# A change to a kernel

A Trainium2 kernel in Tile. Each change is traced through the code before it is run; then its result is given, and at the end why.

## The inputs

From the reference program:

~~~python
D_MODEL = 1024
BATCH = 1
SEQ = 1024
DEPTH = 2
GRID_W = 64
CTX_LEN = 256
HEAD_DIM = 64
A_Q_HEADS = 4
A_KV_HEADS = 2
B_Q_HEADS = 4
B_KV_HEADS = 2
WINDOW = 128
Q_BLOCK = 128
LRU_WIDTH = 512
LRU_BLOCKS = 8
CONV_W = 4
CONV_LEFT = CONV_W // 2
LRU_C = 8.0
D_FF = 4 * D_MODEL
ROPE_BASE = 10000.0
EPS = 1e-6
NEG_INF = -1e30
A_Q = A_Q_HEADS * HEAD_DIM
A_KV = A_KV_HEADS * HEAD_DIM
B_Q = B_Q_HEADS * HEAD_DIM
B_KV = B_KV_HEADS * HEAD_DIM
IN_WIDTHS = (A_Q, A_KV, A_KV, B_Q, B_KV, B_KV, LRU_WIDTH, LRU_WIDTH)
IN_WIDTH = sum(IN_WIDTHS)
MIX_WIDTH = A_Q + B_Q + LRU_WIDTH
kernel_name = 'hybrid_headgroup_diffusion_block'
_drawn_inputs = setup_inputs
def setup_inputs(seed: int = 0) -> dict:
    key = jax.random.key(seed)
    ks = jax.random.split(key, 24)
    def nrm(k, shape, scale):
        return jax.random.normal(k, shape, jnp.float32) * scale
    def gain(k, shape):
        return 1.0 + 0.05 * jax.random.normal(k, shape, jnp.float32)
    hb = LRU_WIDTH // LRU_BLOCKS
    s = jax.random.uniform(ks[19], (DEPTH, 2, LRU_WIDTH), jnp.float32, 0.9, 0.999) ** (1.0 / LRU_C)
    return {
        'x': nrm(ks[0], (BATCH, SEQ, D_MODEL), 1.0),
        'c': nrm(ks[1], (BATCH, D_MODEL), 1.0),
        'ctx': nrm(ks[2], (BATCH, CTX_LEN, D_MODEL), 1.0),
        'c_ctx': nrm(ks[3], (D_MODEL,), 1.0),
        'w_mod': nrm(ks[4], (DEPTH, D_MODEL, 6 * D_MODEL), 0.5 * D_MODEL ** -0.5),
        'b_mod': nrm(ks[5], (DEPTH, 6 * D_MODEL), 0.01),
        'g_pre_mix': gain(ks[6], (DEPTH, D_MODEL)),
        'g_post_mix': gain(ks[7], (DEPTH, D_MODEL)),
        'g_pre_mlp': gain(ks[8], (DEPTH, D_MODEL)),
        'g_post_mlp': gain(ks[9], (DEPTH, D_MODEL)),
        'w_in': nrm(ks[10], (DEPTH, D_MODEL, IN_WIDTH), D_MODEL ** -0.5),
        'g_q_a': gain(ks[11], (DEPTH, HEAD_DIM)),
        'g_k_a': gain(ks[12], (DEPTH, HEAD_DIM)),
        'sink_b': nrm(ks[13], (DEPTH, B_Q_HEADS), 0.5),
        'conv_w': nrm(ks[14], (DEPTH, CONV_W, LRU_WIDTH), CONV_W ** -0.5),
        'conv_b': nrm(ks[15], (DEPTH, LRU_WIDTH), 0.01),
        'lru_w_a': nrm(ks[16], (DEPTH, 2, LRU_BLOCKS, hb, hb), hb ** -0.5),
        'lru_b_a': nrm(ks[17], (DEPTH, 2, LRU_WIDTH), 0.01),
        'lru_w_i': nrm(ks[18], (DEPTH, 2, LRU_BLOCKS, hb, hb), hb ** -0.5),
        'lru_b_i': nrm(ks[20], (DEPTH, 2, LRU_WIDTH), 0.01),
        'lru_lambda': jnp.log(s) - jnp.log1p(-s),
        'w_out': nrm(ks[21], (DEPTH, MIX_WIDTH, D_MODEL), MIX_WIDTH ** -0.5),
        'w_mlp_in': nrm(ks[22], (DEPTH, D_MODEL, D_FF), D_MODEL ** -0.5),
        'w_mlp_out': nrm(ks[23], (DEPTH, D_FF, D_MODEL), D_FF ** -0.5),
    }
def setup_inputs(seed=0):
    import zlib
    import numpy as np
    out = dict(_drawn_inputs(seed))
    spreads = {}
    factors = {'g_post_mix': 2.797,
     'g_post_mlp': 2.69,
     'g_q_a': 8.0,
     'g_k_a': 8.0,
     'sink_b': 64.0,
     'conv_b': 3.991,
     'lru_b_a': 39.116,
     'lru_b_i': 8.0}
    for name, (base, spread) in spreads.items():
        noise = np.random.default_rng([zlib.crc32(name.encode()), seed]).standard_normal(out[name].shape)
        drawn = base * np.exp(spread * noise) if base else spread * noise
        out[name] = __import__('jax').numpy.asarray(drawn.astype(out[name].dtype))
    for name, factor in factors.items():
        out[name] = (out[name] * factor).astype(out[name].dtype)
    return out
~~~

## The kernel

This version passes the check below. Parts that the changes do not touch are left out, as marked.

~~~python
from contextlib import ExitStack
import numpy as np
import concourse.bass as bass
import concourse.tile as tile
from concourse import mybir
from concourse._compat import with_exitstack
F32 = mybir.dt.float32
F32R = mybir.dt.float32r
AF = mybir.ActivationFunctionType
ALU = mybir.AluOpType
AX = mybir.AxisListType
PSUM = bass.MemoryType.PSUM
DRAM = bass.MemoryType.DRAM
P = 128
DM = 1024
SEQ = 1024
CTX = 256
DEPTH = 2
KD = DM // P
DFF = 4096
NFF = DFF // P
GRID_W = 64
HD = 64
ROPE_BASE = 10000.0
EPS = 1e-6
NEG = -1e30
LN_HALF = float(np.log(0.5))
J = 4
QKC = ((6, "kb", False, 0), (4, "b0", False, 0), (5, "b1", False, 0),
       (2, "ka", True, 1), (0, "a0", True, 0), (1, "a1", True, 0))
XGR = (8, 9, 12, 10, 13, 11, 14, 15)
AHEAD = {"in": 2, "v": 2, "out": 2, "w1": 1, "w2": 1}
LO_DVE = ("in", "v")
SQ_POOL = (2, 5, 7)
PRE_POOL = (2, 4, 6)
TOK = (512, 512, 256)
CT = 2
XR0, GR0 = 8, 12
SHUF = [(i + 16) % 32 for i in range(32)]
@with_exitstack
def tile_hybrid_backbone(ctx: ExitStack, tc: tile.TileContext, x, ctxt, cc, w_mod, b_mod, gains,
                         w_in, w_v, gqk, sink, conv, lruw, lrub, lam, w_out, w1, w2,
                         cos, sin, bmask, ident, blk, sel, out):
    nc = tc.nc
    const = ctx.enter_context(tc.tile_pool(name="const", bufs=1))
    dram = ctx.enter_context(tc.tile_pool(name="scratch", bufs=1, space=DRAM))
    upool = ctx.enter_context(tc.tile_pool(name="u", bufs=49))
    cpool = ctx.enter_context(tc.tile_pool(name="c", bufs=24))
    ppool = ctx.enter_context(tc.tile_pool(name="p", bufs=19))
    rawp = ctx.enter_context(tc.tile_pool(name="raw", bufs=3))
    wsp = ctx.enter_context(tc.tile_pool(name="wsp", bufs=3))
    small = ctx.enter_context(tc.tile_pool(name="small", bufs=2))
    ps_mm = ctx.enter_context(tc.tile_pool(name="ps_mm", bufs=3, space=PSUM))
    ps_sc = ctx.enter_context(tc.tile_pool(name="ps_sc", bufs=4, space=PSUM))
    ps_pv = ctx.enter_context(tc.tile_pool(name="ps_pv", bufs=1, space=PSUM))
    vec = nc.vector
    gp = nc.gpsimd
    mm = nc.tensor.matmul
# ... lines 59 to 62 left out
    def act(out, in_, func, **kw):
        want = tset.get(func)
        if want is not None and want != win["set"]:
            ld = nc.scalar.preload_act_table_set(want)
            for i in win["ins"]:
                tc.add_manual_dep(ld.ins, i.name, nosync, reason="table set")
            win.update(set=want, load=ld.ins, ins=[])
        r = nc.scalar.activation(out, in_, func, **kw)
        if want is not None:
            tc.add_manual_dep(r.ins, win["load"].name, nosync, reason="table set")
            win["ins"].append(r.ins)
        return r
    def weave(a, b, na=1, nb=1):
        live = [(a, na), (b, nb)]
        while live:
            for it in list(live):
                for _ in range(it[1]):
                    try:
                        next(it[0])
                    except StopIteration:
                        live.remove(it)
                        break
                    yield
    def run(g):
        for _ in g:
            pass
    def f(ap):
        return ap.bitcast(F32)
    def utile(tt, dt=F32, name="ut"):
        if tt == CT:
            return cpool.tile([P, CTX], dt, tag="c", name=name + "c")
        return upool.tile([P, 512], dt, tag="u", name=name)
    def ptile(n=512, dt=F32, name="pt"):
        return ppool.tile([P, n], dt, tag="p", name=name)
    def mmtile(n=512, name="mmt"):
        return ps_mm.tile([P, n], F32, tag="mm", name=name)
    def sctile(n=512, name="sct"):
        return ps_sc.tile([P, n], F32, tag="sc", name=name)
    def load_const(src, shape, name):
        t = const.tile(shape, F32, name=name)
        nc.sync.dma_start(out=t, in_=src)
        return t
    cc_sb = load_const(cc, [P, KD, 2], "cc_sb")
    lam_sb = load_const(lam, [P, DEPTH * 2 * 4], "lam_sb")
    H, xt0, rs0 = {}, {}, {}
    def x_in(tt, k):
        if tt == CT:
            return ctxt[:, k, :]
        return x[:, k, 512 * tt:512 * tt + 512]
    def start_x(tt):
        xt0[tt] = [utile(tt, name="xt") for k in range(KD)]
        for k in range(KD):
            nc.sync.dma_start(out=xt0[tt][k], in_=x_in(tt, k))
    start_x(2)
    start_x(0)
    bm_sb = load_const(b_mod, [P, DEPTH, 48, 2], "bm_sb")
    g_sb = load_const(gains, [P, DEPTH, 4, KD], "g_sb")
    sel_sb = load_const(sel, [P, 2], "sel_sb")
    id_sb = load_const(ident, [P, P], "id_sb")
    blk_sb = load_const(blk, [P, P], "blk_sb")
    gqk_sb = load_const(gqk, [P, DEPTH, 2], "gqk_sb")
    sink_sb = load_const(sink, [P, DEPTH, 4], "sink_sb")
# ... lines 125 to 127 left out
    kc = const.tile([P, 3], F32, name="kc")
# ... lines 129 to 132 left out
    mean_sb = const.tile([P, P], F32, name="mean_sb")
    vec.memset(mean_sb, 1.0 / DM)
    ones_sb = const.tile([P, HD], F32, name="ones_sb")
    vec.memset(ones_sb, 1.0)
    scol = const.tile([P, KD, 32], F32, name="scol")
    gp.memset(scol, 0.0)
    csig = const.tile([P, KD, 2], F32, name="csig")
    act(csig, cc_sb, AF.Tanh, scale=0.5)
# ... lines 141 to 143 left out
    sp = const.tile([P, 6, nl], F32, name="sp")
    ab, th, e, z, z2, ser = (sp[:, i, :] for i in range(6))
    vec.tensor_scalar(ab, lam_sb, -1.0, None, ALU.mult)
    vec.tensor_tensor(ab, ab, lam_sb, ALU.max)
    act(th, ab, AF.Tanh, scale=1.0 / 32.0)
# ... lines 149 to 152 left out
    for _ in range(4):
# ... lines 154 to 164 left out
    nsp = const.tile([P, DEPTH, 2, 4], F32, name="nsp")
    vec.scalar_tensor_tensor(th, ser, 2.0, th, ALU.mult, ALU.add)
    vec.tensor_scalar(nsp.rearrange("p a b c -> p (a b c)"), th, -4.0, None, ALU.mult)
    def rstd_of(ps, n):
        l = ptile(n, name="rl")
        act(l, ps, AF.Ln, bias=c_eps)
        y0 = ptile(n, name="ry0")
        act(y0, l, AF.Exp, scale=-0.5)
        vec.scalar_tensor_tensor(l, ps, EPS, y0, ALU.add, ALU.mult)
        vec.scalar_tensor_tensor(l, l, -0.5, y0, ALU.mult, ALU.mult)
        vec.scalar_tensor_tensor(y0, l, 1.5, y0, ALU.add, ALU.mult)
        return y0
    def sum_squares(tiles, n, res):
        acc = [None, None]
        for k, t in enumerate(tiles):
            s = ptile(n, name="sq")
# ... lines 181 to 189 left out
        ps = mmtile(n, "ssq")
        mm(ps, mean_sb, acc[0], start=True, stop=True)
        res.append(rstd_of(ps, n))
        yield
    for tt in (2, 0):
        rs0[tt] = []
        run(sum_squares(xt0[tt], TOK[tt], rs0[tt]))
    lrubh = const.tile([P, DEPTH, 2, 2, 4], F32, name="lrubh")
    gp.tensor_scalar(lrubh, lrub_sb, 0.5, None, ALU.mult)
    sink8 = const.tile([P, DEPTH, 4], F32, name="sink8")
    gp.tensor_scalar(sink8, sink_sb, 8.0, None, ALU.mult)
    idr_sb = const.tile([P, P], F32R, name="idr_sb")
    vec.tensor_copy(idr_sb, id_sb)
    mc = const.tile([P, 4, P], F32R, name="mc")
    gp.memset(f(mc), 0.0)
    mods = [const.tile([P, 48, 2], F32, name=f"mods{l}") for l in range(DEPTH)]
    def mod_block(l, b, early=False):
        pg = mmtile(256, "pg")
        for hf in range(2):
            if early:
                raws = [upool.tile([P, 2, 256], F32, tag="u", name="rawe") for _ in range(2)]
                for i, r in enumerate(raws):
                    nc.sync.dma_start(out=r, in_=w_mod[l, b, hf, :, 2 * i:2 * i + 2, :])
                cols = [raws[k // 2][:, k % 2, :] for k in range(4)]
            else:
                raw = rawp.tile([P, 4, 256], F32, tag="raw", name="rawm")
                nc.sync.dma_start(out=raw, in_=w_mod[l, b, hf])
                cols = [raw[:, k, :] for k in range(4)]
            for k in range(4):
                mm(pg[32 * k:32 * k + 32, :], scol[:, 4 * hf + k, :], cols[k],
                   start=(hf == 0), stop=(hf == 1), skip_group_check=True)
        rs = ptile(256, name="rs")
        act(rs, pg, AF.Copy)
        pt = mmtile(4, "ptm")
        for i in range(2):
            mm(pt[:, 2 * i:2 * i + 2], rs[:, P * i:P * i + P], sel_sb, start=True, stop=True,
               skip_group_check=True)
        vec.tensor_tensor(mods[l][:, 2 * b:2 * b + 2, :], pt.rearrange("p (a b) -> p a b", a=2),
                          bm_sb[:, l, 2 * b:2 * b + 2, :], ALU.add)
    coef = [const.tile([P, 4, KD, 2], F32, name=f"coef{l}") for l in range(DEPTH)]
    def make_coef(l, j):
        which, gi, plus = ((1, 0, 1.0), (2, 1, 0.0), (4, 2, 1.0), (5, 3, 0.0))[j]
        for s in range(2):
            vec.scalar_tensor_tensor(coef[l][:, j, :, s], mods[l][:, 8 * which:8 * which + 8, s], plus,
                                     g_sb[:, l, gi, :], ALU.add, ALU.mult)
    def co(l, j, k, tt):
        s = 1 if tt == CT else 0
        return coef[l][:, j, k, s:s + 1]
    def shift(l, which, k, tt):
        s = 1 if tt == CT else 0
        return mods[l][:, 8 * which + k, s:s + 1]
    xs = [[dram.tile([P, TOK[tt]], F32, name=f"xs{tt}_{k}") for k in range(KD)] for tt in range(3)]
    plan = []
    for l in range(DEPTH):
        plan += [("in", l, c, 0) for c, *_ in QKC]
        plan += [("in", l, c, 0) for c in XGR]
        plan += [("v", l, 0, 0), ("v", l, 1, 0)]
        plan += [("in", l, c, 1) for c, *_ in QKC]
        plan += [("out", l, n, g) for g in range(2) for n in range(KD)]
        seq = [j for j in range(NFF)] + [j for j in range(J)]
        prev = None
        for i in range(len(seq) + 1):
            if i < len(seq):
                plan.append(("w1", l, seq[i], i))
            if i:
                plan.append(("w2", l, seq[i - 1], i - 1))
    wq = {"next": 0, "dma": None}
    wt = {}
    def issue_w():
        if wq["next"] >= len(plan):
            return
        kind, l, i, _ = key = plan[wq["next"]]
# ... lines 262 to 264 left out
        raw = rawp.tile(shape, F32, tag="raw", name="raw")
        wq["dma"] = nc.sync.dma_start(out=raw, in_=src).ins
        hi = wsp.tile(shape, F32R, tag="hi", name="whi")
        act(hi, raw, AF.Copy)
        lo = wsp.tile(shape, F32R, tag="lo", name="wlo")
        (vec if kind in LO_DVE else gp).tensor_tensor(lo, raw, f(hi), ALU.subtract)
        wt[key] = (hi, lo)
    def weight(*key):
        ahead = plan.index(key) + AHEAD[key[0]]
        while wq["next"] <= min(ahead, len(plan) - 1):
            issue_w()
        return wt.pop(key)
    def late(dma):
        if wq["dma"] is not None:
            tc.add_manual_dep(dma.ins, wq["dma"].name, nosync, reason="behind the weights")
    def dense(ps, w, xin):
        hi, lo = w
        n = len(xin)
        for k in range(n):
            xh, xl = xin[k]
            mm(ps, hi[:, k, :], xh, start=(k == 0), stop=False)
            mm(ps, hi[:, k, :], xl, start=False, stop=False)
            mm(ps, lo[:, k, :], xh, start=False, stop=(k == n - 1))
    def prenorm(l, j, which, tt, xt, dst, rstd=None):
        n = TOK[tt]
        if rstd is None:
            rstd = []
            yield from sum_squares(xt, n, rstd)
        rstd = rstd[0]
        h = dst[tt] = []
        for k in range(KD):
            hi = utile(tt, F32R, "hhi")
            lo = utile(tt, F32R, "hlo")
            if k in PRE_POOL:
                gp.tensor_tensor(xt[k], xt[k], rstd, ALU.mult)
                act(xt[k], xt[k], AF.Identity, scale=co(l, j, k, tt), bias=shift(l, which, k, tt))
                act(hi, xt[k], AF.Copy)
                gp.tensor_tensor(lo, xt[k], f(hi), ALU.subtract)
            else:
                vec.scalar_tensor_tensor(xt[k], xt[k], co(l, j, k, tt), rstd, ALU.mult, ALU.mult)
                act(hi, xt[k], AF.Identity, bias=shift(l, which, k, tt))
                vec.scalar_tensor_tensor(lo, xt[k], shift(l, which, k, tt), f(hi), ALU.add, ALU.subtract)
            h.append((hi, lo))
            yield
    def postnorm(l, j, tt, y, src, dst):
        n = TOK[tt]
        rstd = []
        yield from sum_squares(y, n, rstd)
        rstd = rstd[0]
        for k in range(KD):
            xr = ptile(n, name="xres")
            late(nc.sync.dma_start(out=xr, in_=src(tt, k)))
            gp.tensor_tensor(y[k], y[k], rstd, ALU.mult)
            vec.scalar_tensor_tensor(y[k], y[k], co(l, j, k, tt), xr, ALU.mult, ALU.add)
            if dst is not None:
                nc.sync.dma_start(out=dst(tt, k), in_=y[k])
            yield
    def x_scr(tt, k):
        return xs[tt][k]
    def x_out(tt, k):
        return out[:, k, 512 * tt:512 * tt + 512]
    for b in range(8):
        mod_block(0, b, early=True)
    make_coef(0, 0)
    for tt in (2, 0):
        run(prenorm(0, 0, 0, tt, xt0[tt], H, rs0[tt]))
    def first_chain():
        start_x(1)
        yield
        yield from prenorm(0, 0, 0, 1, xt0[1], H)
    chain_last = first_chain()
    for l in range(DEPTH):
        wc = l < DEPTH - 1
        order = (2, 0, 1)
        outs = order if wc else (0, 1)
        first, last = (2, 0), (1,)
        f_out = [t for t in first if t in outs]
        qd = {(nm, tt): dram.tile([P, TOK[tt]], F32, name=f"q{nm}_{l}_{tt}")
              for nm in ("a0", "a1", "ka", "b0", "b1", "kb", "g0", "g1", "g2", "g3") for tt in range(3)}
        modq = list(range(8, 24)) if l == 0 else []
        def inproj(chunk, tts, evac, rnd=0):
            w = weight("in", l, chunk, rnd)
            for tt in tts:
                ps = mmtile(TOK[tt], "zin")
                dense(ps, w, H[tt])
                evac(tt, ps)
                yield
            if modq:
                mod_block(0, modq.pop(0))
        XR, XC, HS, GR = {}, {}, {}, {}
        def lru(c):
            w = [conv_sb[:, l, c, j:j + 1] for j in range(4)]
            cb = conv_sb[:, l, c, 4:5]
            graw = ptile(name="graw").rearrange("p (g j) -> p g j", g=4)
            gp.memset(graw, 0.0)
            for b in range(2):
                late(nc.sync.dma_start(out=graw[64 * b:64 * b + 64, :, 64 * b:64 * b + 64], in_=lruw[l, c, b]))
# ... lines 362 to 388 left out
            for d in range(2):
# ... lines 390 to 424 left out
                for tt in tts:
# ... lines 426 to 432 left out
                        h = utile(tt, name="hs")
# ... lines 434 to 436 left out
                    else:
# ... lines 438 to 440 left out
                        if tt in outs:
                            hs = HS[c, tt]
                            gp.tensor_tensor(hs, hs, h, ALU.add)
                            gp.tensor_tensor(hs, hs, GR[c, tt], ALU.mult)
                            nc.sync.dma_start(out=qd[f"g{c}", tt], in_=hs)
                    yield
        def qk_evac(nm, norm, gcol):
            def go(tt, ps):
                n = TOK[tt]
                zc = ptile(n, name="zc")
                act(zc, ps, AF.Copy)
                if norm:
                    sq = ptile(n, name="zsq")
                    act(sq, zc, AF.Square)
                    pn = sctile(n, "zn")
                    mm(pn, blk_sb, sq, start=True, stop=True)
                    rstd = rstd_of(pn, n)
                    vec.scalar_tensor_tensor(zc, zc, gqk_sb[:, l, gcol:gcol + 1], rstd, ALU.mult, ALU.mult)
                if tt != CT:
                    sh = ptile(n, name="zsh")
                    vec.stream_shuffle(sh, zc, SHUF)
                    tb = ptile(n, name="tcos")
                    late(nc.sync.dma_start(out=tb, in_=cos[:, 512 * tt:512 * tt + 512]))
                    gp.tensor_tensor(zc, zc, tb, ALU.mult)
                    tb = ptile(n, name="tsin")
                    late(nc.sync.dma_start(out=tb, in_=sin[:, 512 * tt:512 * tt + 512]))
                    gp.tensor_tensor(sh, sh, tb, ALU.mult)
                    vec.tensor_tensor(zc, zc, sh, ALU.add)
                nc.sync.dma_start(out=qd[nm, tt], in_=zc)
            return go
        def xr_evac(c):
            def go(tt, ps):
                t = utile(tt, name="xr")
                act(t, ps, AF.Copy)
                XR[c, tt] = t
            return go
        def gr_evac(c):
            def go(tt, ps):
                t = ptile(TOK[tt], name="gl")
                act(t, ps, AF.Copy)
                GR[c, tt] = t
            return go
        def qk_proj(tts, rnd, which):
            for i in which:
                chunk, nm, norm, gcol = QKC[i]
                yield from inproj(chunk, [t for t in tts if nm[0] == "k" or t in outs],
                                  qk_evac(nm, norm, gcol), rnd)
        def xg_proj(chunks):
            for c in chunks:
                if c < GR0:
                    yield from inproj(c, order, xr_evac(c - XR0))
                else:
                    yield from inproj(c, outs, gr_evac(c - GR0))
        V = {}
        def v_proj():
            wv = [weight("v", l, hf, 0) for hf in range(2)]
            for tt in order:
                for s in range(0, TOK[tt], 256):
                    vt = upool.tile([P, 2, 256], F32, tag="u", name="vt")
                    for i in range(2):
                        o = s + P * i
                        ps = mmtile(256, "vps")
                        for k in range(KD):
                            whi, wlo = wv[k // 4]
                            hh, hl = H[tt][k]
                            mm(ps, hh[:, o:o + P], whi[:, k % 4, :], start=(k == 0), stop=False)
                            mm(ps, hh[:, o:o + P], wlo[:, k % 4, :], start=False, stop=False)
                            mm(ps, hl[:, o:o + P], whi[:, k % 4, :], start=False, stop=(k == KD - 1))
                        act(vt[:, i, :], ps, AF.Copy)
                        V[tt, o // P] = vt[:, i, :]
                        yield
        feat = {tt: [None] * 8 for tt in outs}
        def split(tt, t):
            hi = utile(tt, F32R, "fhi")
            act(hi, t, AF.Copy)
            lo = utile(tt, F32R, "flo")
            gp.tensor_tensor(lo, t, f(hi), ALU.subtract)
            return hi, lo
        KS = {}
        def kstacks(br):
            for tt in order:
                n = TOK[tt]
                kf = ptile(n, name="kf")
                nc.sync.dma_start(out=kf, in_=qd["k" + br, tt])
                for g in range(2):
                    own = slice(64 * g, 64 * g + 64)
                    oth = slice(64 - 64 * g, 128 - 64 * g)
                    kh = utile(tt, F32R, "kh")
                    kl = utile(tt, F32R, "kl")
                    vec.tensor_copy(kh[own], kf[own])
                    act(kh[oth], kf[own], AF.Copy)
                    vec.tensor_tensor(kl[0:64], kf[own], f(kh[own]), ALU.subtract)
                    gp.memset(f(kl[64:65]), -1.0)
                    KS[br, g, tt] = kh, kl
                    yield
        def attend_prep(tt, g, br, slot, res):
# ... lines 537 to 541 left out
            QS, QM = [], []
# ... lines 543 to 556 left out
            mx = small.tile([P, 2, 4, 4], F32, tag="mx", name="mx")
# ... lines 558 to 594 left out
            for qc in range(nq):
                mm(pm[:, P * qc:P * qc + P], mc[:, qc, :], idr_sb, start=True, stop=True,
                   skip_group_check=True)
            for h in range(2):
                o = 64 * slot + 32 * h
                act(QM[h][64:65, :], pm[o:o + 1, :], AF.Copy)
            res.append((QS, QM))
            yield
        def attend_units(tt, g, br, res):
            QS, QM = res[0]
            n = TOK[tt]
            sinkd = br == "b"
            local = sinkd and tt != CT
            units = [(CT, 0, 0, n), (CT, 1, 0, n)]
            if tt != CT:
                for b in range(8):
                    if br == "a":
                        units.append((b // 4, b % 4, 0, n))
                    else:
# ... lines 614 to 617 left out
            pv = ps_pv.tile([P, n], F32, tag="pv", name="pv")
            pacc = [None, None]
            prob = {}
            def scores(ui):
                kt, j, q0, q1 = units[ui]
                w = q1 - q0
                kh, kl = KS[br, g, kt]
                for h in range(2):
                    ps = sctile(w, "sc")
                    mm(ps, kh[:, P * j:P * j + P], QS[h][:, q0:q1], start=True, stop=False)
                    mm(ps, kl[0:65, P * j:P * j + P], QM[h][0:65, q0:q1], start=False, stop=True)
                    pt = ptile(w, name="prob")
                    act(pt, ps, AF.Exp, scale=0.125)
                    if local and kt != CT:
                        b = 4 * kt + j
                        for qb, step in ((b - 1, 1), (b + 1, -1)):
                            o = P * (qb - 4 * tt) - q0
                            if 0 <= o < w:
                                gp.affine_select(pt[:, o:o + P], pt[:, o:o + P], pattern=[[step, P]],
                                                 compare_op=ALU.is_ge, fill=0.0, base=0,
                                                 channel_multiplier=-step)
                    prob[ui, h] = pt
            def values(ui):
                kt, j, q0, q1 = units[ui]
                vcol = (0 if br == "a" else P) + HD * g
                for h in range(2):
                    pt = prob.pop((ui, h))
                    mm(pv[64 * h:64 * h + 64, q0:q1], V[kt, j][:, vcol:vcol + HD], pt,
                       start=(ui == 0), stop=(ui == len(units) - 1), skip_group_check=True)
                    if ui == 0:
                        pacc[h] = pt
                    else:
                        (gp if h == 0 else vec).tensor_tensor(pacc[h][:, q0:q1], pacc[h][:, q0:q1], pt,
                                                              ALU.add)
            scores(0)
            yield
            for ui in range(len(units)):
                if ui + 1 < len(units):
                    scores(ui + 1)
                values(ui)
                yield
            if sinkd:
                for h in range(2):
                    ex = ptile(n, name="ex")
                    act(ex[0:1, :], f(QM[h][64:65, :]), AF.Exp, scale=-0.125,
                        bias=sink_sb[64:65, l, 2 * g + h:2 * g + h + 1])
                    vec.tensor_tensor(pacc[h][0:1, :], pacc[h][0:1, :], ex[0:1, :], ALU.add)
            den = mmtile(n, "den")
            for h in range(2):
                mm(den[64 * h:64 * h + 64, :], ones_sb, pacc[h], start=True, stop=True,
                   skip_group_check=True)
            lg = ptile(n, name="lg")
            act(lg, den, AF.Ln)
            act(lg, lg, AF.Exp, scale=-1.0)
            w_ = ptile(n, name="w_")
            vec.scalar_tensor_tensor(w_, den, -1.0, lg, ALU.mult, ALU.mult)
            vec.scalar_tensor_tensor(lg, w_, 2.0, lg, ALU.add, ALU.mult)
            vec.tensor_tensor(lg, pv, lg, ALU.mult)
            feat[tt][(0 if br == "a" else 2) + g] = split(tt, lg)
            yield
        preps = {}
        slots = {}
        def prep_gen(job):
            slots[job] = len(slots) % 2
            preps[job] = []
            yield from attend_prep(*job, slots[job], preps[job])
        def attention(jobs, nxt):
            jobs = list(jobs)
            for i, job in enumerate(jobs):
                if job not in preps:
                    yield from prep_gen(job)
                follow = jobs[i + 1] if i + 1 < len(jobs) else nxt
                u = attend_units(*job, preps[job])
                if follow is not None:
                    yield from weave(u, prep_gen(follow), 2, 1)
                else:
                    yield from u
        H2 = {}
        def out_proj(grp, gi):
            for tt in grp:
                for c in range(4):
                    t = ptile(TOK[tt], name="fc")
                    nc.sync.dma_start(out=t, in_=qd[f"g{c}", tt])
                    feat[tt][4 + c] = split(tt, t)
                    yield
            Y[gi] = {tt: [] for tt in grp}
            for nchunk in range(KD):
                w = weight("out", l, nchunk, gi)
                for tt in grp:
                    ps = mmtile(TOK[tt], "yps")
                    dense(ps, w, feat[tt])
                    y = utile(tt, name="y")
                    act(y, ps, AF.Copy)
                    Y[gi][tt].append(y)
                    yield
        def mid_chain(grp, gi):
            for tt in grp:
                src = x_in if l == 0 else x_scr
                yield from postnorm(l, 1, tt, Y[gi][tt], src, x_scr)
                yield from prenorm(l, 2, 3, tt, Y[gi][tt], H2)
        Y = {}
        run(weave(qk_proj(first, 0, range(6)), chain_last, 1, 2))
        run(xg_proj(XGR[0:3]))
        for c in range(3):
            run(weave(lru(c), xg_proj(XGR[3 + 2 * c:5 + 2 * c]), 3, 1))
        def tail_proj():
            yield from v_proj()
            yield from qk_proj(last, 1, range(3))
        run(weave(lru(3), tail_proj(), 2, 1))
        jb = [(tt, g, "b") for tt in outs for g in range(2)]
        ja = [(tt, g, "a") for tt in outs for g in range(2)]
        def a_proj():
            yield from qk_proj(last, 1, range(3, 6))
            yield from kstacks("a")
        run(kstacks("b"))
        run(weave(attention(jb, ja[0]), a_proj(), 3, 1))
        while modq:
            mod_block(0, modq.pop(0))
        if l == 0:
            for j in range(1, 4):
                make_coef(0, j)
        run(attention(ja[:-2], ja[-2]))
        run(weave(attention(ja[-2:], None), out_proj(f_out, 0), 1, 1))
        run(weave(out_proj(last, 1), mid_chain(f_out, 0), 1, 3))
        chain_mid = mid_chain(last, 1)
        ACC = {tt: [None] * KD for tt in outs}
        modq1 = list(range(24)) if l == 0 else []
        def mlp1(tt, w):
            n = TOK[tt]
            ps = mmtile(n, "m1")
            dense(ps, w, H2[tt])
            r = ptile(n, name="relu")
            act(r, ps, AF.Relu)
            gp.tensor_tensor(r, r, r, ALU.mult)
            hi = ptile(n, F32R, "h1hi")
            act(hi, r, AF.Copy)
            lo = ptile(n, F32R, "h1lo")
            vec.tensor_tensor(lo, r, f(hi), ALU.subtract)
            return hi, lo
# ... lines 757 to 771 left out
        Hn = {}
        def end_chain(tts, l=l, wc=wc, ACC=ACC, Hn=Hn):
            for tt in tts:
                yield from postnorm(l, 3, tt, ACC[tt], x_scr, x_scr if wc else x_out)
                if wc:
                    yield from prenorm(l + 1, 0, 0, tt, ACC[tt], Hn)
        allt = f_out + list(last)
        steps = [(j, j, tt, tt == f_out[0]) for j in range(J) for tt in f_out]
        steps += [(j, j, tt, tt == allt[0]) for j in range(J, NFF) for tt in allt]
        nfirst = len(steps)
        steps += [(j, NFF + j, tt, True) for j in range(J) for tt in last]
        def mlp():
            W1, W2 = None, None
            done = None
            for i in range(len(steps) + 1):
                if i < len(steps):
                    j, idx, tt, fresh = steps[i]
                    if fresh:
                        W1 = weight("w1", l, j, idx)
                    h1 = mlp1(tt, W1)
                if done is not None:
                    pj, pidx, ptt, pfresh, ph1 = done
                    if pfresh:
                        W2 = weight("w2", l, pj, pidx)
                    mlp2(ptt, ph1, W2)
                    if modq1 and pfresh:
                        mod_block(1, modq1.pop(0))
                        if not modq1:
                            for jj in range(4):
                                make_coef(1, jj)
                yield i
                if i < len(steps):
                    done = (j, idx, tt, fresh, h1)
        g = mlp()
        npre = J * len(f_out)
        def take(gen, count):
            for _ in range(count):
                try:
                    next(gen)
                except StopIteration:
                    return
                yield
        run(weave(take(g, npre), chain_mid, 1, 4 if wc else 8))
        run(take(g, nfirst + 1 - npre))
        run(weave(g, end_chain(f_out), 1, 12))
        chain_last = end_chain(last)
        if not wc:
            run(chain_last)
        H = Hn
def _pack(inp):
    A = np.ascontiguousarray
    def feat_major(a):
        return A(a.T.reshape(KD, P, -1).transpose(1, 0, 2))
    def vec_cols(a):
        return a.reshape(DEPTH, -1, P).transpose(2, 0, 1)
# ... lines 827 to 858 left out
    f4 = np.float32
# ... lines 860 to 882 left out
_ORDER = ["x", "ctxt", "cc", "w_mod", "b_mod", "gains", "w_in", "w_v", "gqk", "sink", "conv", "lruw",
          "lrub", "lam", "w_out", "w1", "w2", "cos", "sin", "bmask", "ident", "blk", "sel"]
def kernel(**inputs):
# ... lines 886 to 890 left out
    for name in _ORDER:
        a = arrs[name]
        feeds[f"in_{name}"] = a
        args.append(nc.dram_tensor(f"in_{name}", a.shape, F32, kind="ExternalInput").ap())
    o = nc.dram_tensor("out_0", (P, KD, SEQ), F32, kind="ExternalOutput").ap()
# ... lines 896 to 901 left out
~~~

## The check

Each version is built for the chip and then run in the instruction-level simulator with its race detector on. The run must end, and the outputs must be finite and agree with the reference within bounds. A version can fail by a data race, a semaphore race, a deadlock, NaN or inf, wrong values, a read of memory that it has not written, or a refusal by the build. The simulator fills memory that was never written with NaN and refuses most reads of bytes that still belong to an earlier tile. Tile gives a tile its slot at its first write; tiles of one tag take their slots in the order in which the code first writes them, while other ready work may be reordered; a deadlock over slots is found when the kernel is built.

## Change 1, to the kernel above

~~~diff
--- before.py
+++ after.py
@@ -25,9 +25,9 @@
 EPS = 1e-6
 NEG = -1e30
 LN_HALF = float(np.log(0.5))
-J = 4
-QKC = ((6, "kb", False, 0), (4, "b0", False, 0), (5, "b1", False, 0),
-       (2, "ka", True, 1), (0, "a0", True, 0), (1, "a1", True, 0))
+J = 6
+QKC = ((2, "ka", True, 1), (6, "kb", False, 0), (0, "a0", True, 0), (1, "a1", True, 0),
+       (4, "b0", False, 0), (5, "b1", False, 0))
 XGR = (8, 9, 12, 10, 13, 11, 14, 15)
 AHEAD = {"in": 2, "v": 2, "out": 2, "w1": 1, "w2": 1}
 LO_DVE = ("in", "v")
@@ -44,7 +44,7 @@
     nc = tc.nc
     const = ctx.enter_context(tc.tile_pool(name="const", bufs=1))
     dram = ctx.enter_context(tc.tile_pool(name="scratch", bufs=1, space=DRAM))
-    upool = ctx.enter_context(tc.tile_pool(name="u", bufs=49))
+    upool = ctx.enter_context(tc.tile_pool(name="u", bufs=48))
     cpool = ctx.enter_context(tc.tile_pool(name="c", bufs=24))
     ppool = ctx.enter_context(tc.tile_pool(name="p", bufs=19))
     rawp = ctx.enter_context(tc.tile_pool(name="raw", bufs=3))
@@ -72,17 +72,20 @@
             tc.add_manual_dep(r.ins, win["load"].name, nosync, reason="table set")
             win["ins"].append(r.ins)
         return r
-    def weave(a, b, na=1, nb=1):
-        live = [(a, na), (b, nb)]
+    def weave(*pairs):
+        live = [[g, rate, 0.0] for g, rate in pairs]
         while live:
-            for it in list(live):
-                for _ in range(it[1]):
-                    try:
-                        next(it[0])
-                    except StopIteration:
-                        live.remove(it)
-                        break
-                    yield
+            it = min(live, key=lambda v: v[2])
+            it[2] += 1.0 / it[1]
+            try:
+                next(it[0])
+            except StopIteration:
+                live.remove(it)
+                continue
+            yield
+    def chain(*gens):
+        for g in gens:
+            yield from g
     def run(g):
         for _ in g:
             pass
@@ -218,20 +221,26 @@
             for k in range(4):
                 mm(pg[32 * k:32 * k + 32, :], scol[:, 4 * hf + k, :], cols[k],
                    start=(hf == 0), stop=(hf == 1), skip_group_check=True)
-        rs = ptile(256, name="rs")
+        mod_finish()
+        rs = small.tile([P, 256], F32, tag="rs", name="rs")
         act(rs, pg, AF.Copy)
-        pt = mmtile(4, "ptm")
-        for i in range(2):
-            mm(pt[:, 2 * i:2 * i + 2], rs[:, P * i:P * i + P], sel_sb, start=True, stop=True,
-               skip_group_check=True)
-        vec.tensor_tensor(mods[l][:, 2 * b:2 * b + 2, :], pt.rearrange("p (a b) -> p a b", a=2),
-                          bm_sb[:, l, 2 * b:2 * b + 2, :], ALU.add)
+        modp.append((l, b, rs))
+    modp = []
+    def mod_finish():
+        while modp:
+            l, b, rs = modp.pop()
+            pt = mmtile(4, "ptm")
+            for i in range(2):
+                mm(pt[:, 2 * i:2 * i + 2], rs[:, P * i:P * i + P], sel_sb, start=True, stop=True,
+                   skip_group_check=True)
+            vec.tensor_tensor(mods[l][:, 2 * b:2 * b + 2, :], pt.rearrange("p (a b) -> p a b", a=2),
+                              bm_sb[:, l, 2 * b:2 * b + 2, :], ALU.add)
     coef = [const.tile([P, 4, KD, 2], F32, name=f"coef{l}") for l in range(DEPTH)]
-    def make_coef(l, j):
+    def make_coef(l, j, k0=0, k1=KD):
         which, gi, plus = ((1, 0, 1.0), (2, 1, 0.0), (4, 2, 1.0), (5, 3, 0.0))[j]
         for s in range(2):
-            vec.scalar_tensor_tensor(coef[l][:, j, :, s], mods[l][:, 8 * which:8 * which + 8, s], plus,
-                                     g_sb[:, l, gi, :], ALU.add, ALU.mult)
+            vec.scalar_tensor_tensor(coef[l][:, j, k0:k1, s], mods[l][:, 8 * which + k0:8 * which + k1, s], plus,
+                                     g_sb[:, l, gi, k0:k1], ALU.add, ALU.mult)
     def co(l, j, k, tt):
         s = 1 if tt == CT else 0
         return coef[l][:, j, k, s:s + 1]
@@ -323,11 +332,17 @@
         return xs[tt][k]
     def x_out(tt, k):
         return out[:, k, 512 * tt:512 * tt + 512]
-    for b in range(8):
+    pre0 = [prenorm(0, 0, 0, tt, xt0[tt], H, rs0[tt]) for tt in (2, 0)]
+    for b in range(4):
         mod_block(0, b, early=True)
-    make_coef(0, 0)
-    for tt in (2, 0):
-        run(prenorm(0, 0, 0, tt, xt0[tt], H, rs0[tt]))
+        mod_block(0, 4 + b, early=True)
+        mod_finish()
+        make_coef(0, 0, 2 * b, 2 * b + 2)
+        for pg in pre0:
+            next(pg)
+            next(pg)
+    for pg in pre0:
+        run(pg)
     def first_chain():
         start_x(1)
         yield
@@ -340,14 +355,21 @@
         first, last = (2, 0), (1,)
         f_out = [t for t in first if t in outs]
         qd = {(nm, tt): dram.tile([P, TOK[tt]], F32, name=f"q{nm}_{l}_{tt}")
-              for nm in ("a0", "a1", "ka", "b0", "b1", "kb", "g0", "g1", "g2", "g3") for tt in range(3)}
+              for nm in ("a0", "a1", "ka", "b0", "b1", "kb", "f0", "f1", "f2", "f3", "f4", "f5", "f6", "f7") for tt in range(3)}
         modq = list(range(8, 24)) if l == 0 else []
+        pend = []
+        def flush(q):
+            while q:
+                q.pop(0)()
         def inproj(chunk, tts, evac, rnd=0):
             w = weight("in", l, chunk, rnd)
             for tt in tts:
                 ps = mmtile(TOK[tt], "zin")
                 dense(ps, w, H[tt])
-                evac(tt, ps)
+                rest = evac(tt, ps)
+                flush(pend)
+                if rest is not None:
+                    pend.append(rest)
                 yield
             if modq:
                 mod_block(0, modq.pop(0))
@@ -442,31 +464,33 @@
                             hs = HS[c, tt]
                             gp.tensor_tensor(hs, hs, h, ALU.add)
                             gp.tensor_tensor(hs, hs, GR[c, tt], ALU.mult)
-                            nc.sync.dma_start(out=qd[f"g{c}", tt], in_=hs)
+                            nc.sync.dma_start(out=qd[f"f{4 + c}", tt], in_=hs)
                     yield
         def qk_evac(nm, norm, gcol):
             def go(tt, ps):
                 n = TOK[tt]
                 zc = ptile(n, name="zc")
                 act(zc, ps, AF.Copy)
-                if norm:
-                    sq = ptile(n, name="zsq")
-                    act(sq, zc, AF.Square)
-                    pn = sctile(n, "zn")
-                    mm(pn, blk_sb, sq, start=True, stop=True)
-                    rstd = rstd_of(pn, n)
-                    vec.scalar_tensor_tensor(zc, zc, gqk_sb[:, l, gcol:gcol + 1], rstd, ALU.mult, ALU.mult)
-                if tt != CT:
-                    sh = ptile(n, name="zsh")
-                    vec.stream_shuffle(sh, zc, SHUF)
-                    tb = ptile(n, name="tcos")
-                    late(nc.sync.dma_start(out=tb, in_=cos[:, 512 * tt:512 * tt + 512]))
-                    gp.tensor_tensor(zc, zc, tb, ALU.mult)
-                    tb = ptile(n, name="tsin")
-                    late(nc.sync.dma_start(out=tb, in_=sin[:, 512 * tt:512 * tt + 512]))
-                    gp.tensor_tensor(sh, sh, tb, ALU.mult)
-                    vec.tensor_tensor(zc, zc, sh, ALU.add)
-                nc.sync.dma_start(out=qd[nm, tt], in_=zc)
+                def rest():
+                    if norm:
+                        sq = ptile(n, name="zsq")
+                        act(sq, zc, AF.Square)
+                        pn = sctile(n, "zn")
+                        mm(pn, blk_sb, sq, start=True, stop=True)
+                        rstd = rstd_of(pn, n)
+                        vec.scalar_tensor_tensor(zc, zc, gqk_sb[:, l, gcol:gcol + 1], rstd, ALU.mult, ALU.mult)
+                    if tt != CT:
+                        sh = ptile(n, name="zsh")
+                        vec.stream_shuffle(sh, zc, SHUF)
+                        tb = ptile(n, name="tcos")
+                        late(nc.sync.dma_start(out=tb, in_=cos[:, 512 * tt:512 * tt + 512]))
+                        gp.tensor_tensor(zc, zc, tb, ALU.mult)
+                        tb = ptile(n, name="tsin")
+                        late(nc.sync.dma_start(out=tb, in_=sin[:, 512 * tt:512 * tt + 512]))
+                        gp.tensor_tensor(sh, sh, tb, ALU.mult)
+                        vec.tensor_tensor(zc, zc, sh, ALU.add)
+                    nc.sync.dma_start(out=qd[nm, tt], in_=zc)
+                return rest
             return go
         def xr_evac(c):
             def go(tt, ps):
@@ -485,6 +509,7 @@
                 chunk, nm, norm, gcol = QKC[i]
                 yield from inproj(chunk, [t for t in tts if nm[0] == "k" or t in outs],
                                   qk_evac(nm, norm, gcol), rnd)
+            flush(pend)
         def xg_proj(chunks):
             for c in chunks:
                 if c < GR0:
@@ -510,11 +535,11 @@
                         V[tt, o // P] = vt[:, i, :]
                         yield
         feat = {tt: [None] * 8 for tt in outs}
-        def split(tt, t):
+        def split(tt, t, eng):
             hi = utile(tt, F32R, "fhi")
             act(hi, t, AF.Copy)
             lo = utile(tt, F32R, "flo")
-            gp.tensor_tensor(lo, t, f(hi), ALU.subtract)
+            eng.tensor_tensor(lo, t, f(hi), ALU.subtract)
             return hi, lo
         KS = {}
         def kstacks(br):
@@ -600,7 +625,7 @@
                 act(QM[h][64:65, :], pm[o:o + 1, :], AF.Copy)
             res.append((QS, QM))
             yield
-        def attend_units(tt, g, br, res):
+        def attend_units(tt, g, br, res, spill):
             QS, QM = res[0]
             n = TOK[tt]
             sinkd = br == "b"
@@ -654,52 +679,65 @@
             for ui in range(len(units)):
                 if ui + 1 < len(units):
                     scores(ui + 1)
+                if ui == 1:
+                    flush(afin)
                 values(ui)
                 yield
-            if sinkd:
+            flush(afin)
+            pvs = ptile(n, name="pvs")
+            act(pvs, pv, AF.Copy)
+            def finish():
+                if sinkd:
+                    for h in range(2):
+                        ex = ptile(n, name="ex")
+                        act(ex[0:1, :], f(QM[h][64:65, :]), AF.Exp, scale=-0.125,
+                            bias=sink_sb[64:65, l, 2 * g + h:2 * g + h + 1])
+                        vec.tensor_tensor(pacc[h][0:1, :], pacc[h][0:1, :], ex[0:1, :], ALU.add)
+                den = mmtile(n, "den")
                 for h in range(2):
-                    ex = ptile(n, name="ex")
-                    act(ex[0:1, :], f(QM[h][64:65, :]), AF.Exp, scale=-0.125,
-                        bias=sink_sb[64:65, l, 2 * g + h:2 * g + h + 1])
-                    vec.tensor_tensor(pacc[h][0:1, :], pacc[h][0:1, :], ex[0:1, :], ALU.add)
-            den = mmtile(n, "den")
-            for h in range(2):
-                mm(den[64 * h:64 * h + 64, :], ones_sb, pacc[h], start=True, stop=True,
-                   skip_group_check=True)
-            lg = ptile(n, name="lg")
-            act(lg, den, AF.Ln)
-            act(lg, lg, AF.Exp, scale=-1.0)
-            w_ = ptile(n, name="w_")
-            vec.scalar_tensor_tensor(w_, den, -1.0, lg, ALU.mult, ALU.mult)
-            vec.scalar_tensor_tensor(lg, w_, 2.0, lg, ALU.add, ALU.mult)
-            vec.tensor_tensor(lg, pv, lg, ALU.mult)
-            feat[tt][(0 if br == "a" else 2) + g] = split(tt, lg)
-            yield
+                    mm(den[64 * h:64 * h + 64, :], ones_sb, pacc[h], start=True, stop=True,
+                       skip_group_check=True)
+                lg = ptile(n, name="lg")
+                act(lg, den, AF.Ln)
+                act(lg, lg, AF.Exp, scale=-1.0)
+                w_ = ptile(n, name="w_")
+                vec.scalar_tensor_tensor(w_, den, -1.0, lg, ALU.mult, ALU.mult)
+                vec.scalar_tensor_tensor(lg, w_, 2.0, lg, ALU.add, ALU.mult)
+                vec.tensor_tensor(pvs, pvs, lg, ALU.mult)
+                fi = (0 if br == "a" else 2) + g
+                if spill:
+                    nc.sync.dma_start(out=qd[f"f{fi}", tt], in_=pvs)
+                else:
+                    feat[tt][fi] = split(tt, pvs, vec)
+            afin.append(finish)
+        afin = []
         preps = {}
         slots = {}
         def prep_gen(job):
             slots[job] = len(slots) % 2
             preps[job] = []
             yield from attend_prep(*job, slots[job], preps[job])
-        def attention(jobs, nxt):
-            jobs = list(jobs)
+        def attention(jobs, nxt=None, keep=()):
             for i, job in enumerate(jobs):
                 if job not in preps:
                     yield from prep_gen(job)
                 follow = jobs[i + 1] if i + 1 < len(jobs) else nxt
-                u = attend_units(*job, preps[job])
+                u = attend_units(*job, preps[job], job not in keep)
                 if follow is not None:
-                    yield from weave(u, prep_gen(follow), 2, 1)
+                    yield from weave((u, 2), (prep_gen(follow), 1))
                 else:
                     yield from u
+            if nxt is None:
+                flush(afin)
         H2 = {}
         def out_proj(grp, gi):
             for tt in grp:
-                for c in range(4):
-                    t = ptile(TOK[tt], name="fc")
-                    nc.sync.dma_start(out=t, in_=qd[f"g{c}", tt])
-                    feat[tt][4 + c] = split(tt, t)
-                    yield
+                for c in (4, 5, 6, 7, 0, 1, 2, 3):
+                    if feat[tt][c] is None:
+                        t = ptile(TOK[tt], name="fc")
+                        nc.sync.dma_start(out=t, in_=qd[f"f{c}", tt])
+                        feat[tt][c] = split(tt, t, gp if c % 2 else vec)
+                        yield
             Y[gi] = {tt: [] for tt in grp}
             for nchunk in range(KD):
                 w = weight("out", l, nchunk, gi)
@@ -716,29 +754,32 @@
                 yield from postnorm(l, 1, tt, Y[gi][tt], src, x_scr)
                 yield from prenorm(l, 2, 3, tt, Y[gi][tt], H2)
         Y = {}
-        run(weave(qk_proj(first, 0, range(6)), chain_last, 1, 2))
+        run(weave((qk_proj(first, 0, range(6)), 1), (chain_last, 2)))
         run(xg_proj(XGR[0:3]))
         for c in range(3):
-            run(weave(lru(c), xg_proj(XGR[3 + 2 * c:5 + 2 * c]), 3, 1))
+            run(weave((lru(c), 3), (xg_proj(XGR[3 + 2 * c:5 + 2 * c]), 1)))
+        jf = [(tt, g, br) for br in "ab" for tt in f_out for g in range(2)]
+        jl = [(tt, g, br) for br in "ba" for tt in last for g in range(2)]
         def tail_proj():
             yield from v_proj()
-            yield from qk_proj(last, 1, range(3))
-        run(weave(lru(3), tail_proj(), 2, 1))
-        jb = [(tt, g, "b") for tt in outs for g in range(2)]
-        ja = [(tt, g, "a") for tt in outs for g in range(2)]
-        def a_proj():
-            yield from qk_proj(last, 1, range(3, 6))
+            yield from qk_proj(last, 1, (0, 1))
             yield from kstacks("a")
-        run(kstacks("b"))
-        run(weave(attention(jb, ja[0]), a_proj(), 3, 1))
+        run(weave((lru(3), 2), (tail_proj(), 1)))
+        def b_proj():
+            yield from kstacks("b")
+            yield from qk_proj(last, 1, range(2, 6))
+        run(weave((attention(jf, jl[0]), 3), (b_proj(), 1)))
         while modq:
             mod_block(0, modq.pop(0))
+        mod_finish()
         if l == 0:
             for j in range(1, 4):
                 make_coef(0, j)
-        run(attention(ja[:-2], ja[-2]))
-        run(weave(attention(ja[-2:], None), out_proj(f_out, 0), 1, 1))
-        run(weave(out_proj(last, 1), mid_chain(f_out, 0), 1, 3))
+        def last_part():
+            yield from weave((attention(jl[:2], jl[2]), 1), (kstacks("a"), 1))
+            yield from attention(jl[2:], None, jl[-1:])
+            yield from out_proj(last, 1)
+        run(weave((last_part(), 1), (chain(out_proj(f_out, 0), mid_chain(f_out, 0)), 1)))
         chain_mid = mid_chain(last, 1)
         ACC = {tt: [None] * KD for tt in outs}
         modq1 = list(range(24)) if l == 0 else []
@@ -797,6 +838,7 @@
                     if modq1 and pfresh:
                         mod_block(1, modq1.pop(0))
                         if not modq1:
+                            mod_finish()
                             for jj in range(4):
                                 make_coef(1, jj)
                 yield i
@@ -811,9 +853,9 @@
                 except StopIteration:
                     return
                 yield
-        run(weave(take(g, npre), chain_mid, 1, 4 if wc else 8))
+        run(weave((take(g, npre), 1), (chain_mid, 4 if wc else 8)))
         run(take(g, nfirst + 1 - npre))
-        run(weave(g, end_chain(f_out), 1, 12))
+        run(weave((g, 1), (end_chain(f_out), 12)))
         chain_last = end_chain(last)
         if not wc:
             run(chain_last)
~~~

### Trace

1. Hunks in order.
- `J` goes 4→6 and `QKC` is reordered, which alters `plan`.
- Tag "u" goes 49→48.
- `weave` becomes a rate scheduler, and `chain` is added.
- `mod_block` keeps `rs` in `small` (2 x 1 KiB) and defers its "ptm" to `mod_finish`. `make_coef` takes a k range.
- The first prenorm is interleaved with the early mod blocks.
- `qd` g0..g3 becomes f0..f7. `qk_evac` returns a deferred `rest`.
- `split` takes an engine.
- `attend_units` copies `pv` to `pvs`, defers `finish`, and spills features to `qd`.
- `out_proj` reloads the spilled features.
- Phases are reordered, and `kstacks("a")` is built twice.

Partly left out: `attend_prep`, `attend_units`, `lru`, `sum_squares`, `mlp2`, `issue_w`.

2. Space. One "u" slot is 512*4 = 2048 bytes, and "rs" adds 2*256*4 = 2048. The net is zero.

3. Are coefficients written before use? At b=0, blocks 0 and 4 give mods columns 0,1 and 8,9. `mod_finish()` flushes the second, since the first was flushed inside the second `mod_block`. `make_coef(0,0,0,2)` then covers k=0,1, and two `next(pg)` per generator consume k=0 and k=1, because a given `rstd` skips the sum. At b=3 the columns are 6,7 and 14,15. Closed by `make_coef(0, 0, 2 * b, 2 * b + 2)`. The later `mod_finish()` calls precede `make_coef(0, j)` and `make_coef(1, jj)`.

4. Weight order. Round 1 consumes QKC (0,1) and then 2..5, matching `plan` after "v". The MLP list uses `range(J)` and steps use `NFF + j`, both with J=6. In layer 0 the group-0 "out" weights end at chain yield 32, while attention over four jobs takes more than 40 yields before `out_proj(last, 1)`. The order holds.

5. Deferred `rest`: `qk_proj` ends with `flush(pend)`, so "ka" and "kb" of tile 1 are stored before `kstacks("a")` and `kstacks("b")` are traced. No early read.

6. Is f3 of tile 0 stored before its reload in layer 1? The last job of `jf` leaves its `finish` in `afin`, flushed at `ui == 1` of jl[0]. In `weave((u, 2), (prep, 1))` the steps run u, prep, u, u, so the flush is attention step 4. Alternating with `kstacks("a")`, that is step 7 of `last_part`. The loads run 4,5,6,7,0,1,2,3, so f3 is chain yield 8. The store is traced first, by one yield.

7. `finish` reads `pvs`, `pacc` and `QM`, all captured per call. `split(tt, pvs, vec)` and `tensor_tensor(pvs, pvs, lg)` have SBUF operands starting at partition 0. For jl[-1] `feat` is filled directly; `flush(afin)` after `nxt is None` precedes `out_proj(last, 1)`.

8. Tag "u" at the end of layer 0: at most ACC[1] 8 + H2[1] 16 + ACC[0] 8 + Hn[0] 16 = 48, which fits. In the last part the printed holders are KS b 8, KS a 8, V 5 and feat[0] 16, then Y[0] up to 8, while KS b frees by g. Whether QS and QM also lie in "u" is left out, so this cannot be totalled.

9. Tag "c" has 24 slots, unchanged. In layer 0 `f_out` is (2, 0), and `kstacks` walks CT in `order`, so each branch holds 2 g x 2 = 4 CT tiles. At the start of `last_part` KS b holds 4, the rebuilt KS a holds 4, and `out_proj` writes feat[2] as 8 x 2 = 16. That is 24, full. KS b CT tiles then free after units 0 and 1 of jl[0] (g=0) and jl[1] (g=1).

10. Next come the Y[2] tiles, 8 more in "c": `y = utile(tt, name="y")` at chain yields 17, 19, ..., 31. feat[2] stays until the eighth CT `dense`. KS a's four CT tiles stay until jl[2] and jl[3] read them. 16 + 4 + 4 = 24, so Y[2] number 5 (yield 25) is a 25th tile. In the older version jobs `ja[-2:]` ran alongside `out_proj`, so those KS a CT tiles were consumed at once; here two "b" jobs stand in front.

11. Can that fifth tile get a slot? One way is feat[2], which needs the CT `dense` of chunk 7. Chunks 4, 5 and 6 of CT would each hold a "mm" bank awaiting `act(y, ps, AF.Copy)`, and "mm" has three. Chunk 7 then has no bank. The other way is units 0 and 1 of jl[2], which free the g=0 CT pair.

12. When are those units traced? Let a prep have p yields. A b job on tile 1 has 2 CT units and, for a window of 128, key blocks 3..7: 7 units, 8 yields. `kstacks` takes 6 of the first 12 steps. So jl[0] ends near step 14+p, and jl[1] near 22+2p. Meanwhile chain yield 33 enters `mid_chain`, where `sum_squares` writes its "sq" tiles in tag "p" from Y[2][0..7]. From k=4 on these wait for the missing Y[2] tiles.

13. The probability tiles of jl[2] are `ptile(w, name="prob")`, also tag "p". If unit 1 of jl[2] is traced after "sq" of k=4, its tile stands behind it in tag order. Then "sq" waits for Y[2][4], Y[2][4] waits for a KS a CT slot, and that slot waits for unit 1. The ring closes for p of about 5 or more; p=4 just escapes. If the hidden `pm` of the prep is an "mm" tile, it can also stand behind the three blocked banks.

14. The yields of `attend_prep` are partly left out. One final yield shows, and four query chunks (`range(nq)`) with `mx` shaped [P, 2, 4, 4] leave room for several more, but p is not fixed by printed lines.

15. Other places. `pv` has one buffer, and `act(pvs, pv, AF.Copy)` precedes the next job's allocation, so Tile orders its reuse. PSUM pools total 3+4+1 = 8 banks, unchanged. gpsimd touches no PSUM in the added lines. Values are algebraically the same; the DRAM spill keeps F32.

16. Weighing: arithmetic, names and write-before-read close. The open place is tag "c" in layer 0, overcommitted by one to four tiles while KS a waits behind two b jobs, with a ring through "mm" and "p" for plausible prep lengths. The build would find such a ring. The forecast is a slot deadlock, with real doubt because p is unseen.

Verdict before the run: it deadlocks (chance of passing: 42 in 100).

### Result

The version deadlocked.

~~~text
DeadlockException: Deadlock detected!
Tile yc_5650 (needed by I-5651, InstActivation from kernel.py::70) is waiting for a slot of tag 'c' of pool 'c' (bufs=24); all of that tag's slots are held by fhic_4957, fhic_4971, fhic_4989, fhic_5001, fhic_5019, fhic_5033, fhic_5072, fhic_5084, floc_4959, floc_4973, floc_4991, floc_5003, floc_5021, floc_5035, floc_5074, floc_5086, khc_4963, khc_4993, klc_4964, klc_4994, yc_5294, yc_5374, yc_5454, yc_5538.
Tile sc_6044 (needed by I-6045, InstMatmult from kernel.py::652) is waiting for a slot of tag 'sc' (without tag= or offset=, a tile's tag is its name) of pool 'ps_sc' (bufs=4); all of that tag's slots are held by sc_6002, sc_6007, sc_6029, sc_6034.
Tile whi_5905 (needed by I-5906, InstActivation from kernel.py::70) is waiting for a slot of tag 'hi' of pool 'wsp' (bufs=3); all of that tag's slots are held by whi_5621, whi_5715, whi_5811.
Tile raw_6682 (needed by I-6683, InstDMACopy from kernel.py::275) is waiting for a slot of tag 'raw' (without tag= or offset=, a tile's tag is its name) of pool 'raw' (bufs=3); all of that tag's slots are held by raw_5903, raw_6610, raw_6646.
Tile yps_5858 (needed by I-5859, InstMatmult from kernel.py::294) is waiting for a slot of tag 'mm' of pool 'ps_mm' (bufs=3); all of that tag's slots are held by yps_5625, yps_5719, yps_5815.
If the tiles on a line above must be live at the same time, raise bufs= for their tag or give some of them another tag.
  line 938, in kernel: with tile.TileContext(nc, schedule_with_timeline_sim=True) as tc:
~~~

## Trying a fix

Steps 9 to 11 found it. `yc_5650` is the fifth Y[2] tile; the 24 "c" slots hold sixteen `fhic`/`floc`, four `khc`/`klc` and four `yc`. Also, `yps_5858` waits behind three "mm" banks. The chain must start only when the "a" jobs start reading KS a.

~~~diff
--- before.py
+++ after.py
@@ -776,6 +776,6 @@
             for j in range(1, 4):
                 make_coef(0, j)
+        run(weave((attention(jl[:2], jl[2]), 1), (kstacks("a"), 1)))
         def last_part():
-            yield from weave((attention(jl[:2], jl[2]), 1), (kstacks("a"), 1))
             yield from attention(jl[2:], None, jl[-1:])
             yield from out_proj(last, 1)
~~~

Both "b" jobs now precede the chain. `jl[2]` scores its context units in the first steps, before Y[2] number 5 at yield 25. `jl[3]` does so near step 13+p, before number 7 at yield 29 for any likely p. Group 1 "out" weights are asked for at step 30+p, so their order holds. The main risks are a tag "u" total with hidden query tiles, and slot fits in the MLP or layer 1 that the first deadlock hid. Chance of passing: 66 in 100.

The patched version passed the check.

The run confirms that starting the chain with `jl[2]` removes the slot deadlock, and that "u", the MLP and layer 1 fit; it was not run on a chip. The patch cures the fault but orders more than needed. "must start only" is too strong: just the context tile overfills "c", yet tile 0 waits too, also in layer 1. The overlap of the chain with the two "b" jobs is given up. The words "for any likely p" are not supported: step 13+p comes before yield 29 only for p up to 16, and p rests on left-out lines of `attend_prep`. The pass does not depend on that order alone, since numbers 7 and 8 of Y[2] can wait on two "mm" banks while the third serves the rest, and the last context `dense` then releases feat[2].

## Why change 1 failed

The deciding rule is the check's: a tile gets its slot at its first write, and tiles of one tag are first written in code order. So a later writer of "c" cannot pass the waiting `y`, and the slot that `y` needs comes only from a reader that can run without that `y`.

Before the change, `attention(ja[-2:], None)` was woven with `out_proj(f_out, 0)`. The readers of the context key tiles ran beside the `y` writes, with no other jobs in between, and `mid_chain` started only afterwards.

On a chip. The build stops while the instructions are being ordered, so no program exists and nothing reaches a chip.

The trace in hindsight. The forecast was right, and steps 9 to 11 decided it.

Step 10, "consumed at once", is false for half of the tiles: in the older order the g=1 pair was last read by the last job, after the twelve yields of `ja[-2]`.

The step count behind step 13 can be made exact: scores(1) of jl[2] falls at step 25 + 2p, against yield 33, which enters `mid_chain`. But the ring that step 13 draws through "p" does not follow from that count. The key slot is released by the matmuls of scores(1), which need "sc" slots and no `prob` tile, and those slots come free with the last units of jl[1]. So p of about 5 does not by itself close it; `prob` tiles of jl[1] would have to stand behind "sq". Also p, `pm` and the yields inside `sum_squares` rest on left-out lines.

The first result settles that a ring closes; it does not settle whether "p" or "mm" closes it, and no line of the message names "p". The patched version passed with the "a" jobs beside the chain, which bears out the placement of the key readers as the fault. The doubt of step 8 about "u" is not reported as a blocked tag.

To carry over. When a change moves work that writes one slot tag ahead of the jobs that release that tag's tiles, count the holders at the new point in code order. Then check that enough of the holders have last readers that do not stand, through data or another tag, behind the tile that waits.
